# A change to a kernel

A Trainium2 kernel in raw Bass. Each change is traced through the code before it is run; then its result is given, and at the end why.

## The inputs

From the reference program:

~~~python
D_MODEL = 2048
BATCH = 1
SEQ = 256
DEPTH = 1
DEC_BATCH = 8
DEC_SEQ = 4
PAST_LEN = 2048
PAGE_SIZE = 128
D_MIX = D_MODEL
D_MLSTM = D_MIX // 2
N_HEADS = 4
HEAD_DIM = D_MLSTM // N_HEADS
D_CONV = D_MIX - D_MLSTM
CONV_WIDTH = 31
D_FF = 5632
CHUNK = 64
EPS = 1e-6
FFN_RES = 0.5
D_IN = 4 * D_MLSTM + 2 * D_CONV + 2 * N_HEADS
kernel_name = "hymba_mlstm_conformerconv_macaron_step"
_drawn_inputs = setup_inputs
def setup_inputs(seed: int = 0) -> dict:
    key = jax.random.key(seed)
    ks = iter(jax.random.split(key, 40))
    nrm = lambda shape, s: jax.random.normal(next(ks), shape, jnp.float32) * s
    gain = lambda shape: 1.0 + nrm(shape, 0.05)
    Lr = DEPTH
    b_f = jnp.broadcast_to(jnp.linspace(3.0, 6.0, N_HEADS, dtype=jnp.float32), (Lr, N_HEADS)) + nrm((Lr, N_HEADS), 0.01)
    return {
        "x_prompt": nrm((BATCH, SEQ, D_MODEL), 1.0),
        "x_sample": nrm((DEC_BATCH, DEC_SEQ, D_MODEL), 1.0),
        "state_mlstm_C": nrm((Lr, DEC_BATCH, N_HEADS, HEAD_DIM, HEAD_DIM), 0.1),
        "state_mlstm_n": nrm((Lr, DEC_BATCH, N_HEADS, HEAD_DIM), 0.1),
        "state_mlstm_m": nrm((Lr, DEC_BATCH, N_HEADS), 1.0),
        "state_conv": nrm((Lr, DEC_BATCH, CONV_WIDTH - 1, D_CONV), 0.5),
        "g_ffn1_pre": gain((Lr, D_MODEL)),
        "w_ffn1_gate": nrm((Lr, D_MODEL, D_FF), D_MODEL ** -0.5),
        "w_ffn1_up": nrm((Lr, D_MODEL, D_FF), D_MODEL ** -0.5),
        "w_ffn1_down": nrm((Lr, D_FF, D_MODEL), D_FF ** -0.5),
        "g_ffn1_post": gain((Lr, D_MODEL)),
        "g_mix_pre": gain((Lr, D_MODEL)),
        "w_in": nrm((Lr, D_MODEL, D_IN), D_MODEL ** -0.5),
        "b_igate": nrm((Lr, N_HEADS), 0.1),
        "b_fgate": b_f,
        "w_dw": nrm((Lr, CONV_WIDTH, D_CONV), CONV_WIDTH ** -0.5),
        "b_dw": nrm((Lr, D_CONV), 0.02),
        "g_conv_ln": gain((Lr, D_CONV)),
        "b_conv_ln": nrm((Lr, D_CONV), 0.02),
        "w_out": nrm((Lr, D_MIX, D_MODEL), D_MIX ** -0.5),
        "g_mix_post": gain((Lr, D_MODEL)),
        "g_ffn2_pre": gain((Lr, D_MODEL)),
        "w_ffn2_gate": nrm((Lr, D_MODEL, D_FF), D_MODEL ** -0.5),
        "w_ffn2_up": nrm((Lr, D_MODEL, D_FF), D_MODEL ** -0.5),
        "w_ffn2_down": nrm((Lr, D_FF, D_MODEL), D_FF ** -0.5),
        "g_ffn2_post": gain((Lr, D_MODEL)),
    }
def setup_inputs(seed=0):
    import zlib
    import numpy as np
    out = dict(_drawn_inputs(seed))
    spreads = {}
    factors = {'b_dw': 3.473, 'b_conv_ln': 7.614, 'g_ffn2_post': 3.455}
    for name, (base, spread) in spreads.items():
        noise = np.random.default_rng([zlib.crc32(name.encode()), seed]).standard_normal(out[name].shape)
        drawn = base * np.exp(spread * noise) if base else spread * noise
        out[name] = __import__('jax').numpy.asarray(drawn.astype(out[name].dtype))
    for name, factor in factors.items():
        out[name] = (out[name] * factor).astype(out[name].dtype)
    return out
~~~

## The kernel

This version passes the check below. Parts that the changes do not touch are left out, as marked.

~~~python
from contextlib import ExitStack
import concourse.bass as bass
import concourse.mybir as mybir
import numpy as np
F32 = mybir.dt.float32
F32R = mybir.dt.float32r
ALU = mybir.AluOpType
ACT = mybir.ActivationFunctionType
AX_X = mybir.AxisListType.X
P = 128
D_MODEL = 2048
D_FF = 5632
SEQ = 256
NB, NT = 8, 4
NS = NB * NT
TOK = SEQ + NS
H, DH = 4, 256
DC = DH // P
D_MLSTM = H * DH
D_CONV = D_MODEL - D_MLSTM
# ... lines 21 to 23 left out
XC = D_MODEL // P
CC = D_CONV // P
CH = 8
SLOTS = 4
PIECE = CH * P
FF_HALVES = (24, 20)
HEAD_TILES = 12
# ... lines 31 to 37 stand in the diff
FFN_TILES = sum(2 * n + XC for n in FF_HALVES)
GATE_P, GATE_T = FFN_PIECES, FFN_TILES
HEAD_P, HEAD_T = GATE_P + XC // CH, GATE_T + 1
OUT_P, OUT_T = HEAD_P + H * HEAD_TILES * XC // CH, HEAD_T + H * HEAD_TILES
FFN2_P, FFN2_T = OUT_P + XC * XC // CH, OUT_T + XC
PIECES = FFN2_P + FFN_PIECES
GAINS = ("g_ffn1_pre", "g_ffn1_post", "g_mix_pre", "g_mix_post", "g_ffn2_pre", "g_ffn2_post")
V_TAP = len(GAINS) * XC
V_BDW = V_TAP + CC * TAPS
V_GLN = V_BDW + CC
V_BLN = V_GLN + CC
VEC = V_BLN + CC
R_BM, R_EM, R_GK, R_WI, ROWS = 0, TOK, 2 * TOK, 3 * TOK, 3 * TOK + NS
# ... lines 51 to 53 left out
def at(base, per, i):
    return base if i is None else i * per + base
class Chain:
    def __init__(self, eng, sem):
        self.eng, self.sem, self.base, self.k, self.i, self.per = eng, sem, 0, 0, None, 0
    def link(self, ins):
        ins.then_inc(self.sem, 1)
        self.k += 1
        self.eng.wait_ge(self.sem, at(self.base + self.k, self.per, self.i))
# ... lines 63 to 67 left out
def hybrid_layer_kernel(nc, stream, x_in, vecs, gate_vec, c_in, n_in, conv_in,
                        y_out, cp_out, np_out, cs_out, ns_out, m_out, conv_out):
    with ExitStack() as ctx:
        def sb(name, shape, dt=F32):
            return ctx.enter_context(nc.sbuf_tensor(name, shape, dt))
        def sem(name):
            return ctx.enter_context(nc.semaphore(name))
        x = sb("x_res", [P, XC, TOK])
        xh = sb("xh", [P, XC, TOK], F32R)
# ... lines 77 to 79 left out
        vec = sb("vec", [P, VEC])
        ones = sb("ones", [P, P])
# ... lines 82 to 85 left out
        warm = sb("warm", [P, 8])
        sq = sb("sq", [P, 2, TOK])
        scr = sb("scr", [P, 7, TOK])
# ... lines 89 to 104 left out
        mh = place("mh", [P, D_MLSTM // P, TOK], F32R)
        ml = place("ml", [P, D_MLSTM // P, TOK], F32R)
        qkvo = place("qkvo", [P, 4, DC, TOK])
        yc = place("yc", [P, CC, TOK])
        c_at = arena[0]
        C = place("C", [P, NB, DC, DH])
# ... lines 111 to 119 left out
        bc = place("bc", [P, ROWS])
# ... lines 121 to 146 left out
        sq8 = qkvo[:, :, :, :].rearrange("p a b t -> p (a b) t")
        sg8 = C[:, :, :, :].rearrange("p b c e -> p (b c e)")[:, 0:CC * TOK].rearrange("p (c t) -> p c t", c=CC)
        bank = [ctx.enter_context(nc.psum_tensor(f"bank{i}", [P, 512], F32)) for i in range(8)]
        landed = [sem(f"piece_landed{s}") for s in range(SLOTS)]
        x_landed = [sem(f"x_landed{c}") for c in range(4)]
        vec_landed, small_landed = sem("vec_landed"), sem("small_landed")
        hi_ready = sem("hi_ready")
        lo_ready = [sem("lo_ready_even"), sem("lo_ready_odd")]
        piece_done = sem("piece_done")
        tile_evicted = sem("tile_evicted")
        consts_ready = sem("consts_ready")
        x_hi, x_ready, x_new = sem("x_hi"), sem("x_ready"), sem("x_new")
        sq_ready, ssq_added, ssq_clear = sem("sq_ready"), sem("ssq_added"), sem("ssq_clear")
        xsq_ready, xsq_sum, t_ready, rpost_ready = sem("xsq_ready"), sem("xsq_sum"), sem("t_ready"), sem("rpost_ready")
        norm_sum, norm_var, norm_sd = sem("norm_sum"), sem("norm_var"), sem("norm_sd")
        sig_ready, gated, h_f32, h_hi, h_ready = (sem("sig_ready"), sem("gated"), sem("h_f32"),
                                                  sem("h_hi"), sem("h_ready"))
        dve_chain, act_chain, pool_chain = sem("dve_chain"), sem("act_chain"), sem("pool_chain")
        pads_ready, az_ready, e_ready, e1_ready, ln_ready = (sem("pads_ready"), sem("az_ready"), sem("e_ready"),
                                                             sem("e1_ready"), sem("ln_ready"))
        args_ready, rows_ready, m_ready = sem("args_ready"), sem("rows_ready"), sem("m_ready")
        sel_ready, rowsT_done, bc_ready, col_ready = (sem("sel_ready"), sem("rowsT_done"), sem("bc_ready"),
                                                      sem("col_ready"))
        hist_landed, hist_ready, sigb_ready, u_ready = (sem("hist_landed"), sem("hist_ready"),
                                                        sem("sigb_ready"), sem("u_ready"))
        newc_ready, conv_done, ysum_added = sem("newc_ready"), sem("conv_done"), sem("ysum_added")
        w_exp, w_ready = sem("w_exp"), sem("w_ready")
        tr_done, tr_evicted, gkm_ready, qw_ready, den_ready = (
# ... lines 175 to 181 stand in the diff
                                                      sem("small_stored"))
        ln_sum, ln_mu, ln_cent, ln_sq, ln_sqsum, ln_var, ln_sd = (
            sem("ln_sum"), sem("ln_mu"), sem("ln_cent"), sem("ln_sq"), sem("ln_sqsum"), sem("ln_var"), sem("ln_sd"))
        ln_yn, ln_z, ln_sig, ln_silu, ln_hi, conv_ready = (
            sem("ln_yn"), sem("ln_z"), sem("ln_sig"), sem("ln_silu"), sem("ln_hi"), sem("conv_ready"))
        nn_ready = sem("nn_ready")
        block = ctx.enter_context(nc.Block())
        def gain(name, c):
            k = GAINS.index(name) * XC + c
            return vec[:, k:k + 1]
# ... lines 192 to 209 left out
        def _(sp):
            sp.dma_start(vec[:, :], vecs).then_inc(vec_landed, 16)
# ... lines 212 to 231 left out
        def _(pe):
            def tile_start(T, per, i):
                if i is not None or T >= 4:
                    pe.wait_ge(tile_evicted, at(T - 3, per, i))
            def piece_start(g, per, i):
                pe.wait_ge(lo_ready[g % 2], at(g // 2 + 1, per // 2, i))
# ... lines 238 to 244 left out
            def project(T, g, tper, gper, i, x_from=None, between=None):
                tile_start(T, tper, i)
                for n in range(XC // CH):
                    piece_start(g + n, gper, i)
                    for j in range(CH):
# ... lines 250 to 252 left out
                        last = multiply(T, g + n, j, k, xh, xl, k == 0, k == XC - 1)
                        if j == CH - 1:
                            last.then_inc(piece_done, 1)
                        if between is not None:
                            between(k)
            def project_two(T, g, x_from):
                tile_start(T, 0, None)
                tile_start(T + 1, 0, None)
                for n in range(XC // CH):
                    for j in range(CH):
                        k = n * CH + j
                        pe.wait_ge(x_ready, x_from + k + 1)
                        for t in range(2):
                            if j == 0:
                                piece_start(g + 2 * t + n, 0, None)
                            last = multiply(T + t, g + 2 * t + n, j, k, xh, xl, k == 0, k == XC - 1)
# ... lines 269 to 277 stand in the diff
                for f in range(tiles * n_chunks):
                    t, k = divmod(f, n_chunks)
                    if k == 0:
                        tile_start(T + t, tper, i)
                    if f % CH == 0:
                        piece_start(g + f // CH, gper, i)
                        pe.wait_ge(h_ready, h_from + min(n_chunks, k + CH))
                    last = multiply(T + t, g + f // CH, f % CH, k, hh, hl, k == 0, k == n_chunks - 1)
                    if f % CH == CH - 1:
                        last.then_inc(piece_done, 1)
# ... lines 288 to 322 left out
            def broadcast_rows(h):
                pe.wait_ge(args_ready, 1)
                pe.wait_ge(rows_ready, 4)
                pe.wait_ge(sel_ready, at(1, 1, h))
                pe.wait_ge(tile_evicted, at(HEAD_T + 1, HEAD_TILES, h))
# ... lines 328 to 337 left out
            def to_token_major(h):
                pe.wait_ge(tile_evicted, at(HEAD_T + 8, HEAD_TILES, h))
# ... lines 340 to 374 left out
            def scores(h):
                pe.wait_ge(col_ready, at(1, 1, h))
                pe.wait_ge(tile_evicted, at(HEAD_T + 10, HEAD_TILES, h))
# ... lines 378 to 382 left out
                mm.then_inc(sc_done, 1)
            def denominators(h):
                pe.wait_ge(st_ready, at(1, 1, h))
# ... lines 386 to 394 left out
                mm.then_inc(num_done, 1)
            def attend(h):
                pe.wait_ge(cu_evicted, at(NB + 1, NB + 1, h))
                for e in range(DC):
# ... lines 399 to 405 left out
                    pe.matmul(out[:, SEQ:TOK], qct[:, e * P:(e + 1) * P], ident[0:NS, 0:NS],
                              start=False, stop=True, skip_group_check=True).then_inc(num_done, 1)
            with pe.Fori(0, H) as h:
                def in_first_o(k):
                    if k == CH:
                        scores(h)
                    elif k > CH:
                        query_memory(h, k - CH - 1)
# ... lines 414 to 420 left out
                for q in range(HEAD_TILES):
                    project(HEAD_T + q, HEAD_P + 2 * q, HEAD_TILES, 2 * HEAD_TILES, h,
                            between=in_first_o if q == 10 else in_second_o if q == 11 else None)
                    if q == 4:
                        broadcast_rows(h)
                    if q == 8:
# ... lines 427 to 438 stand in the diff
                last.then_inc(piece_done, 1)
            def multiply_conv(T, g, j):
                out = bank[T % 4][:, 0:TOK]
                wh = whi[:, g % SLOTS, j * P:(j + 1) * P]
                wl = wlo[:, g % SLOTS, j * P:(j + 1) * P]
                pe.matmul(out, wh, xh[:, j, :], start=False, stop=False)
                pe.matmul(out, wh, xh[:, CC + j, :], start=False, stop=False)
                return pe.matmul(out, wl, xh[:, j, :], start=False, stop=(j == CH - 1))
# ... lines 447 to 464 stand in the diff
                    out_half(OUT_T + q, OUT_P + q, q, False, i)
                for q in range(4):
                    out_half(OUT_T + q, OUT_P + 4 + q, q, True, i)
            keep_warm(8)
            pe.wait_ge(ssq_added, SQ_BUFS + 2 * XC)
            column_sums(bank[4][:, 0:TOK], ssq[:, :])
            keep_warm(20)
# ... lines 472 to 475 left out
        def _(act):
            def split_hi(g, per=0, i=None):
                if g >= PIECES:
                    return
                act.wait_ge(landed[g % SLOTS], at(16 * (g // SLOTS + 1), 16 * per // SLOTS, i))
                if g >= SLOTS or i is not None:
                    act.wait_ge(piece_done, at(g - 3, per, i))
                act.activation(whi[:, g % SLOTS, :], raw[:, g % SLOTS, :], ACT.Copy).then_inc(hi_ready, 1)
            def norm_root(k, scale):
                act.activation(warm[:, k:k + 1], ones[:, 0:1], ACT.Sqrt)
                act.wait_ge(norm_var, k + 1)
                act.activation(scr[:, 6, :], scr[:, 5, :], ACT.Sqrt, scale=scale).then_inc(norm_sd, 1)
            def x_operands(g, pre, n_new, splits):
                for c in range(XC):
# ... lines 490 to 496 left out
                    act.activation(xh[:, c, :], x[:, c, :], ACT.Copy, scale=gain(pre, c)).then_inc(x_hi, 1)
                    if n_new is not None or c % 2:
                        act.activation(y[:, c, :], x[:, c, :], ACT.Square).then_inc(xsq_ready, 1)
            def ffn(g, T, f_from, sq_from, norm_at):
                for half, n in enumerate(FF_HALVES):
                    def body(i, first):
                        for jj in range(2):
# ... lines 504 to 516 left out
                            act.activation(scr[:, 2, :], scr[:, jj, :], ACT.Sigmoid).then_inc(sig_ready, 1)
# ... lines 518 to 532 left out
                    last = g + per * loops == PIECES
# ... lines 534 to 552 left out
            ffn(0, 0, 0, 0, 0)
            split_hi(GATE_P + 3)
            norm_root(1, 4.0)
            x_operands(GATE_P, "g_mix_pre", 0, NEXT_SPLITS)
            norm_root(2, 1.0)
            act.wait_ge(az_ready, 1)
            act.activation(scr[0:H, 3, :], scr[0:H, 2, :], ACT.Exp, scale=-1.0).then_inc(e_ready, 1)
# ... lines 560 to 572 stand in the diff
            with act.Fori(0, H) as h:
                for q in range(HEAD_TILES):
                    if q == 0:
                        act.wait_ge(hi_ready, at(HEAD_P + 5, 2 * HEAD_TILES, h))
                        act.dma_start(hist[:, :, :], conv_in[h]).then_inc(hist_landed, 16)
                    if q in (1, 3):
                        act.wait_ge(tile_evicted, at(HEAD_T + q + 1, HEAD_TILES, h))
                        act.activation(scr[:, 2, :], scr[:, 1, :], ACT.Sigmoid).then_inc(sigb_ready, 1)
                    if q == 1:
                        act.wait_ge(hist_landed, at(16, 16, h))
                        for j in range(2):
                            act.activation(up_dec(j, HIST), hist[:, j, :].rearrange("p (b w) -> p b w", b=NB),
                                           ACT.Copy).then_inc(hist_ready, 1)
                    if q in (2, 4):
# ... lines 587 to 590 left out
                        act.activation(newc[:, j, HIST:NEW_C].rearrange("p (b w) -> p b w", b=NB),
                                       up_dec(j, HIST, NT), ACT.Copy).then_inc(newc_ready, 1)
# ... lines 593 to 602 left out
                    if q == 5:
# ... lines 604 to 607 left out
                        act.activation(wt[0:NS, SEQ + P:SEQ + P + NS], bc[0:NS, R_BM + SEQ:R_BM + TOK], ACT.Exp,
                                       bias=cols[:, 0:1]).then_inc(w_exp, 1)
                    if q == 8:
# ... lines 611 to 613 left out
                        for b in range(NB):
                            last = act.activation(ksm[:, b, :], bank[7][0:NS, DH:2 * DH], ACT.Copy,
                                                  scale=gkm[:, b:b + 1])
                        last.then_inc(tr_evicted, 1)
                    if q == 9:
                        act.wait_ge(tr_done, at(3, 3, h))
                        act.activation(vtok[:, :, :].rearrange("p t e -> p (t e)"), bank[5][:, :], ACT.Copy)
                        for t in range(2):
                            last = act.activation(ktg[:, t, :], bank[6][:, t * DH:(t + 1) * DH], ACT.Copy,
                                                  scale=colc[:, 2 + t:3 + t])
                        last.then_inc(tr_evicted, 1)
                    if q == 11:
                        act.wait_ge(num_done, at(1, 3, h))
                        act.activation(scr[:, 2, :], bank[7][:, 0:TOK], ACT.Abs).then_inc(den_ready, 1)
                    if q in (10, 11):
                        o = q - 10
                        act.wait_ge(tile_evicted, at(HEAD_T + q + 1, HEAD_TILES, h))
                        act.activation(qkvo[:, 3, o, :], scr[:, o, :], ACT.Sigmoid).then_inc(osig_ready, 1)
                    if q == 10:
                        act.wait_ge(qc_done, at(1, 1, h))
                        act.activation(qct[:, :], bank[7][0:NS, 0:DH], ACT.Copy).then_inc(qc_evicted, 1)
# ... lines 635 to 641 stand in the diff
                    split_hi(HEAD_P + 2 * q + 5, 2 * HEAD_TILES, h)
                    split_hi(HEAD_P + 2 * q + 6, 2 * HEAD_TILES, h)
# ... lines 644 to 661 stand in the diff
                        split_hi(OUT_P + p + LOOK + 8 * i0, 8, i)
                    if p >= 4:
                        t = p - 4
                        act.wait_ge(tile_evicted, at(OUT_T + t + 1 + 4 * i0, 4, i))
                        n = XC + t + 4 * i0
                        act.wait_ge(ssq_added, at(SQ_BUFS + n - 1, 4, i))
                        act.activation(sq[:, n % 2, :], y[:, at(t + 4 * i0, 4, i), :], ACT.Square).then_inc(sq_ready, 1)
# ... lines 669 to 671 left out
            split_hi(FFN2_P + 3)
            norm_root(3, 1.0)
            x_operands(FFN2_P, "g_ffn2_pre", XC, NEXT_SPLITS)
# ... lines 675 to 677 left out
        def _(dve):
            chain = Chain(dve, dve_chain)
            link = chain.link
            def split_lo(g, per=0, i=None):
                if g % 2 or g >= PIECES:
                    return
                dve.wait_ge(hi_ready, at(g + 1, per, i))
                dve.tensor_tensor(wlo[:, g % SLOTS, :], raw[:, g % SLOTS, :], whi[:, g % SLOTS, :].bitcast(F32),
                                  ALU.subtract).then_inc(lo_ready[0], 1)
            def norm_factor(k, out):
# ... lines 688 to 691 left out
                ins = dve.reciprocal(out[:, :], scr[:, 6, :])
                if out is rpost:
                    ins.then_inc(rpost_ready, 1)
                else:
                    link(ins)
            def x_lo(pre, c, n_x):
                dve.wait_ge(x_hi, n_x + c + 1)
                dve.scalar_tensor_tensor(out=xl[:, c, :], in0=x[:, c, :], scalar=gain(pre, c),
                                         in1=xh[:, c, :].bitcast(F32), op0=ALU.mult, op1=ALU.subtract)\
                   .then_inc(x_ready, 1)
            def x_operands(g, pre, n_x, splits):
                for c in range(XC):
                    for p in splits:
                        if splits[p] == c:
                            split_lo(g + p)
# ... lines 707 to 721 stand in the diff
                theirs = 0
                for c in range(XC):
                    if c + 1 in mine:
                        if c + 1 > mine[0]:
                            dve.wait_ge(x_new, n_new + c - 1)
                        link(dve.tensor_tensor(scr[:, 4, :], y[:, c + 1, :], rpost[:, :], ALU.mult))
                    if c not in mine:
# ... lines 729 to 731 left out
                    dve.scalar_tensor_tensor(out=x[:, c, :], in0=t, scalar=gain(post, c),
                                             in1=x[:, c, :], op0=ALU.mult, op1=ALU.add).then_inc(x_new, 1)
            def square_tree(k, g):
                dve.wait_ge(xsq_ready, k)
                n = XC // 2
                while n:
                    ins = dve.tensor_tensor(y[:, 0:n, :], y[:, 0:n, :], y[:, n:2 * n, :], ALU.add)
# ... lines 739 to 745 left out
            def evict_scaled(T, tper, i, out, k=None):
                src = bank[T % 4][:, 0:TOK]
                if k is None:
                    ins = dve.tensor_tensor(out, src, rstd[:, :], ALU.mult)
                else:
                    ins = dve.scalar_tensor_tensor(out=out, in0=src, scalar=k, in1=rstd[:, :], op0=ALU.mult,
                                                   op1=ALU.mult)
                ins.then_inc(tile_evicted, 1)
                dve.wait_ge(tile_evicted, at(T + 1, tper, i))
            def ffn(g, T, f_from, norm_at):
                for half, n in enumerate(FF_HALVES):
                    def body(i, first):
                        for jj in range(2):
# ... lines 759 to 763 left out
                            dve.wait_ge(piece_done, at(g + 4 * jj + 2, 8, i))
# ... lines 765 to 769 left out
                            dve.wait_ge(piece_done, at(g + 4 * jj + 4, 8, i))
                            evict_scaled(T + 2 * jj + 1, 4, i, scr[:, 3, :])
                            dve.wait_ge(gated, at(f + 1, 2, i))
                            dve.tensor_tensor(scr[:, 4, :], scr[:, 5 + jj, :], scr[:, 3, :], ALU.mult).then_inc(h_f32, 1)
# ... lines 774 to 793 left out
            def down_body(g, T, tiles, n, per, i, half, d0):
                t = 0
                for p in range(per):
                    split_lo(g + p + LOOK, per, i)
                    if (p + 1) * CH >= (t + 1) * n:
                        dve.wait_ge(piece_done, at(g + p + 1, per, i))
# ... lines 800 to 803 left out
                        else:
                            ins = dve.tensor_tensor(out, src, out, ALU.add)
# ... lines 806 to 814 left out
            dve.wait_ge(piece_done, GATE_P + 2)
# ... lines 816 to 818 left out
            dve.tensor_tensor(g_f, gates[32:32 + H, 0:TOK], rstd[32:32 + H, :], ALU.mult).then_inc(tile_evicted, 1)
# ... lines 820 to 827 left out
            dve.tensor_scalar(g_e, g_e, 1.0, None, ALU.add).then_inc(e1_ready, 1)
# ... lines 829 to 833 left out
            for k in range(2):
                dve.tensor_copy(padded(lfb, k), compact(g_lf, k))
                last = dve.tensor_copy(padded(lfm, k), compact(g_lf, k))
# ... lines 837 to 839 left out
            for k in range(2):
                dve.tensor_tensor(compact(rows[:, R_BM:R_BM + TOK], k), padded(bsum, k), padded(mrun, k), ALU.subtract)
                last = dve.tensor_tensor(compact(rowc[:, :], k), padded(igp, k), padded(bsum, k), ALU.subtract)
# ... lines 843 to 848 left out
            dve.tensor_tensor(g_in[:, 0:NS].rearrange("h (b t) -> h b t", b=NB), bm_dec,
                              m0.broadcast_to([H, NB, NT]), ALU.add).then_inc(args_ready, 1)
# ... lines 851 to 853 left out
            def conv_taps(j, a, b):
                acc_p = scr[:, 3, 0:SEQ]
                acc_d = scr[:, 3, SEQ:TOK].rearrange("p (b t) -> p b t", b=NB)
                for k in range(a, b):
                    w = wcur[:, j, k:k + 1]
                    if k == 0:
                        dve.tensor_scalar(acc_p, up_prompt(j, SEQ), w, bcur[:, j:j + 1], ALU.mult, ALU.add)
                        ins = dve.tensor_scalar(acc_d, up_dec(j, NT), w, bcur[:, j:j + 1], ALU.mult, ALU.add)
                    else:
                        dve.scalar_tensor_tensor(out=acc_p, in0=up_prompt(j, SEQ, k), scalar=w, in1=acc_p,
                                                 op0=ALU.mult, op1=ALU.add)
# ... lines 865 to 871 stand in the diff
                for q in range(HEAD_TILES):
                    if q < 11:
                        split_lo(HEAD_P + 2 * q + 4, 2 * HEAD_TILES, h)
                    if q < 10:
# ... lines 876 to 881 stand in the diff
                        dve.tensor_copy(bcur[:, :], vec[:, bass.ds(h * 2 + V_BDW, 2)])
                        dve.tensor_scalar(sel[:, :], ones[0:H, :], ident[0:H, bass.ds(h, 1)], None,
                                          ALU.mult).then_inc(sel_ready, 1)
                        dve.wait_ge(sel_ready, at(1, 1, h))
                    elif q == 1:
                        evict_scaled(T, HEAD_TILES, h, scr[:, 1, :])
                    elif q == 2:
                        dve.wait_ge(u_ready, at(1, 2, h))
                        evict_scaled(T, HEAD_TILES, h, scr[:, 0, :])
                        conv_taps(0, 0, 8)
                    elif q == 3:
                        evict_scaled(T, HEAD_TILES, h, scr[:, 1, :])
                        conv_taps(0, 8, 16)
                    elif q in (4, 5):
                        evict_scaled(T, HEAD_TILES, h, k_[:, q - 4, :], DH ** -0.5)
# ... lines 897 to 907 left out
                        else:
                            dve.tensor_copy(yc[:, h * 2, :], scr[:, 3, :]).then_inc(conv_done, 1)
# ... lines 910 to 914 left out
                    elif q in (8, 9):
# ... lines 916 to 918 left out
                        else:
                            dve.wait_ge(bc_ready, at(2, 2, h))
                            wi = bc[:, R_WI:ROWS].rearrange("p (b t) -> p b t", b=NB)
                            for c in range(DC):
                                last = dve.tensor_tensor(
                                    qw[c], qkvo[:, 0, c, SEQ:TOK].rearrange("p (b t) -> p b t", b=NB), wi, ALU.mult)
                            link(last)
                            for c in range(DC):
                                last = dve.tensor_tensor(
# ... lines 928 to 931 left out
                            last.then_inc(qw_ready, 1)
                            conv_taps(1, 20, TAPS)
                            dve.tensor_copy(yc[:, h * 2 + 1, :], scr[:, 3, :]).then_inc(conv_done, 1)
                            dve.wait_ge(conv_done, at(2, 2, h))
                    elif q == 10:
                        dve.wait_ge(sc_done, at(1, 1, h))
# ... lines 938 to 940 left out
                        dve.tensor_tensor(st[0:NS, n:n + NS], bank[4][0:NS, n:n + NS], wt[0:NS, n:n + NS],
                                          ALU.mult).then_inc(st_ready, 1)
                        dve.wait_ge(piece_done, at(HEAD_P + 2 * q + 2, 2 * HEAD_TILES, h))
                        evict_scaled(T, HEAD_TILES, h, scr[:, 0, :])
                        for b in range(NB + 1):
                            dve.wait_ge(cu_done, at(b + 1, NB + 1, h))
                            src = bank[5 + b % 2][:, :]
                            if b < NB:
                                Cb = C[:, b, :, :].rearrange("p c e -> p (c e)")
                                g_st = bc[:, R_WI + b * NT + NT - 1:R_WI + (b + 1) * NT]
                                dve.scalar_tensor_tensor(out=Cb, in0=Cb, scalar=g_st, in1=src, op0=ALU.mult,
                                                         op1=ALU.add).then_inc(cu_evicted, 1)
                            else:
                                dve.wait_ge(stored, at(48, 48, h))
# ... lines 955 to 960 stand in the diff
                        link(dve.tensor_reduce(nred[:, :, :].rearrange("p c b -> p (c b)"),
                                               scr[:, 5:7, SEQ:TOK].rearrange("p c (b t) -> p c b t", b=NB), AX_X,
                                               ALU.add))
                        g_st = bc[:, R_WI:ROWS].rearrange("p (b t) -> p b t", b=NB)[:, :, NT - 1:NT]
                        for c in range(DC):
                            last = dve.tensor_tensor(scr[:, 3, c * NB:(c + 1) * NB],
                                                     n0[:, bass.ds(h, 1), c, :].rearrange("p o b -> p (o b)"),
                                                     g_st.rearrange("p b t -> p (b t)"), ALU.mult)
                        link(last)
                        dve.tensor_tensor(nns[:, bass.ds(h, 1), :, :].rearrange("p o c b -> p (o c b)"),
# ... lines 971 to 1011 stand in the diff
                        split_lo(OUT_P + p + LOOK, 8, i)
                    if p >= 4:
                        t = p - 4
                        dve.wait_ge(piece_done, at(OUT_P + p + 1, 8, i))
                        dve.tensor_copy(y[:, at(t, 4, i), :], bank[(OUT_T + t) % 4][:, 0:TOK]).then_inc(tile_evicted, 1)
            dve.wait_ge(stored, 32 + 48 * H)
# ... lines 1018 to 1028 left out
        def _(pool):
            def split_lo(g, per=0, i=None):
                if g % 2 == 0 or g >= PIECES:
                    return
                pool.wait_ge(hi_ready, at(g + 1, per, i))
                pool.tensor_tensor(wlo[:, g % SLOTS, :], raw[:, g % SLOTS, :], whi[:, g % SLOTS, :].bitcast(F32),
                                   ALU.subtract).then_inc(lo_ready[1], 1)
# ... lines 1036 to 1040 left out
            def add_sq(n, per=0, i=None):
                pool.wait_ge(sq_ready, at(n + 1, per, i))
                pool.tensor_tensor(ssq[:, :], ssq[:, :], sq[:, n % 2, :], ALU.add).then_inc(ssq_added, 1)
                pool.wait_ge(ssq_added, at(SQ_BUFS + n + 1, per, i))
            def times_rpost(n_new, c):
                if n_new + c >= 4:
                    pool.wait_ge(x_new, n_new + c - 3)
                pool.tensor_tensor(scr[:, c % 4, :], y[:, c, :], rpost[:, :], ALU.mult).then_inc(t_ready, 1)
# ... lines 1049 to 1052 left out
            def ffn(g, T, f_from, sq_from, k):
                for half, n in enumerate(FF_HALVES):
                    def body(i, first):
                        for jj in range(2):
# ... lines 1057 to 1065 left out
                            pool.tensor_tensor(scr[:, 5 + jj, :], scr[:, jj, :], scr[:, 2, :], ALU.mult).then_inc(gated, 1)
# ... lines 1067 to 1092 left out
            pool.memset(ones[:, :], 1.0).then_inc(ssq_added, SQ_BUFS)
# ... lines 1094 to 1096 left out
            for c in range(XC):
# ... lines 1098 to 1100 left out
                if c % 2 == 0:
                    pool.wait_ge(x_landed[c // 4], 16)
                    pool.tensor_tensor(y[:, c, :], x[:, c, :], x[:, c, :], ALU.mult).then_inc(xsq_ready, 1)
# ... lines 1104 to 1129 left out
            with pool.Fori(0, H) as h:
                for q in range(HEAD_TILES):
# ... lines 1132 to 1140 left out
                    if q == 6:
                        pool.wait_ge(w_exp, at(1, 1, h))
                        pool.wait_ge(tile_evicted, at(HEAD_T + 6, HEAD_TILES, h))
# ... lines 1144 to 1152 left out
                        pool.tensor_tensor(scr[:, 6, :], qkvo[:, 1, 1, :], bc[:, R_GK:R_GK + TOK], ALU.mult)\
                            .then_inc(kg_ready, 1)
                        pool.affine_select(out=dec, in_=dec, compare_op=ALU.is_ge, fill=0.0, base=0,
                                           pattern=[[-NT, NB], [0, NT]], channel_multiplier=1).then_inc(w_ready, 1)
                    if q in (6, 11):
                        j = 0 if q == 6 else 1
                        pool.wait_ge(conv_done, at(j + 1, 2, h))
# ... lines 1160 to 1179 stand in the diff
                        split_lo(OUT_P + p + LOOK, 8, i)
                    if p >= 4:
                        add_sq(XC + p - 4, 4, i)
            out_body(None)
            with pool.Fori(1, XC // 4) as i:
                out_body(i)
            split_lo(FFN2_P + 3)
# ... lines 1187 to 1264 left out
~~~

## The check

Each version is built for the chip and then run in the instruction-level simulator with its race detector on. The run must end, and the outputs must be finite and agree with the reference within bounds. A version can fail by a data race, a semaphore race, a deadlock, NaN or inf, wrong values, a read of memory that it has not written, or a refusal by the build. The simulator fills memory that was never written with NaN and refuses most reads of bytes that still belong to an earlier tile. The race detector takes semaphore waits and drains, with what follows from them, as order. Queue order serves between TensorE's matmuls and transposes, except in the row-tile case below; on another engine it does not order a compute instruction's write after an earlier compute instruction's read, whatever the distance. It also counts as data races, when nothing orders them, two engines on one PSUM bank and 32-partition quadrant, reads included; two matmuls from different row tiles of one tiling mode into one bank and quadrant; and two Pool instructions in which different Q7 cores both read or both write the same 16 partitions, the cores being counted from each operand's start partition. A wait on an engine's compute instruction covers its earlier compute instructions. Most reads of SBUF or PSUM bytes last written under another tensor's name are refused, padding included.

## Change 1, to the kernel above

~~~diff
--- before.py
+++ after.py
@@ -31,7 +31,7 @@
 LOOK = 3
 SQ_BUFS = 2
 START_SPLITS = {0: 0, 1: 1, 2: 2, 3: 6, 4: 10}
-NEXT_SPLITS = {4: 14}
+NEXT_SPLITS = {4: 11}
 UP_PIECES = [2 * n * XC // CH for n in FF_HALVES]
 DOWN_PIECES = [XC * n // CH for n in FF_HALVES]
 FFN_PIECES = sum(UP_PIECES) + sum(DOWN_PIECES)
@@ -175,7 +175,8 @@
             sem("tr_done"), sem("tr_evicted"), sem("gkm_ready"), sem("qw_ready"), sem("den_ready"))
         qc_done, qc_evicted, cu_done, cu_evicted = (sem("qc_done"), sem("qc_evicted"), sem("cu_done"),
                                                     sem("cu_evicted"))
-        sc_done, st_ready, num_done, hm_num = sem("sc_done"), sem("st_ready"), sem("num_done"), sem("hm_num")
+        sc_done, st_ready, num_done, rden_ready, ro_ready = (sem("sc_done"), sem("st_ready"), sem("num_done"),
+                                                             sem("rden_ready"), sem("ro_ready"))
         osig_ready, hm_ready, hm_hi, mix_ready, kg_ready, kg_read = (
             sem("osig_ready"), sem("hm_ready"), sem("hm_hi"), sem("mix_ready"), sem("kg_ready"), sem("kg_read"))
         c_landed, stored, out_stored, small_stored = (sem("c_landed"), sem("c_stored"), sem("out_stored"),
@@ -269,9 +270,9 @@
                             if t == 0 and n == 0 and j == CH - 1:
                                 last.then_inc(piece_done, 1)
                 last.then_inc(piece_done, 3)
-            def keep_warm(n):
+            def keep_warm(n, out=bank[5]):
                 for _ in range(n):
-                    pe.matmul(bank[5][:, 0:P], ones[:, :], ones[:, :], start=True, stop=True)
+                    pe.matmul(out[:, 0:P], ones[:, :], ones[:, :], start=True, stop=True)
             def column_sums(out, src):
                 pe.matmul(out, ones[:, :], src, start=True, stop=True).then_inc(norm_sum, 1)
             def down(T, g, per_tile, tiles, n_chunks, tper, gper, i, h_from):
@@ -427,12 +428,10 @@
                         to_token_major(h)
                     if q == 11:
                         attend(h)
-            def out_half(T, g, q, lo, i, conv_from=None):
+            def out_half(T, g, q, lo, i):
                 piece_start(g, 8, i)
                 for j in range(CH):
                     if lo:
-                        if conv_from is not None:
-                            pe.wait_ge(conv_ready, conv_from + j + 1)
                         last = multiply_conv(T, g, j)
                     else:
                         last = multiply(T, g, j, j, mh, ml, j == 0, False)
@@ -447,18 +446,27 @@
             pe.wait_ge(ysum_added, 2 * H)
             pe.wait_ge(st_ready, H)
             pe.matmul(bank[4][:, 0:TOK], ones[:, :], ysum, start=True, stop=True).then_inc(ln_sum, 1)
+            tile_start(OUT_T, 0, None)
+            keep_warm(14, bank[OUT_T % 4])
             pe.wait_ge(mix_ready, 2 * H)
             for q in range(4):
                 tile_start(OUT_T + q, 0, None)
                 out_half(OUT_T + q, OUT_P + q, q, False, None)
-                if q == 0:
-                    pe.wait_ge(hm_num, 2 * H)
+                if q == 1:
+                    pe.wait_ge(hm_ready, 2 * H)
                     for c in range(CC):
                         pe.wait_ge(ln_sq, c + 1)
                         mm = pe.matmul(bank[5][:, 0:TOK], ones[:, :], sq8[:, c, :], start=(c == 0), stop=(c == CC - 1))
                     mm.then_inc(ln_sqsum, 1)
-            for q in range(4):
-                out_half(OUT_T + q, OUT_P + 4 + q, q, True, None, 0 if q == 0 else None)
+            for j in range(CH):
+                pe.wait_ge(conv_ready, j + 1)
+                for q in range(2):
+                    if j == 0:
+                        piece_start(OUT_P + 4 + q, 0, None)
+                    last = multiply_conv(OUT_T + q, OUT_P + 4 + q, j)
+            last.then_inc(piece_done, 2)
+            for q in range(2, 4):
+                out_half(OUT_T + q, OUT_P + 4 + q, q, True, None)
             with pe.Fori(1, XC // 4) as i:
                 for q in range(4):
                     tile_start(OUT_T + q, 4, i)
@@ -560,13 +568,13 @@
             split_hi(HEAD_P + 3)
             act.wait_ge(e1_ready, 1)
             act.activation(scr[0:H, 4, :], scr[0:H, 3, :], ACT.Ln).then_inc(ln_ready, 1)
+            split_hi(HEAD_P + 4)
             act.wait_ge(args_ready, 1)
             for k in range(2):
                 act.activation(compact(rows[:, R_EM:R_EM + TOK], k), padded(mrun, k), ACT.Exp, scale=-1.0)\
                    .then_inc(rows_ready, 1)
             act.activation(rows[:, R_GK:R_GK + TOK], scr[0:H, 6, :], ACT.Exp).then_inc(rows_ready, 1)
             act.activation(rows[:, R_WI:ROWS], scr[0:H, 0, 0:NS], ACT.Exp).then_inc(rows_ready, 1)
-            split_hi(HEAD_P + 4)
             act.wait_ge(m_ready, 1)
             act.dma_start(m_out[:, 0:NT], mout[:, 0:NT]).then_inc(stored, 16)
             act.dma_start(m_out[:, NT:1 + NB], mout[:, NT:1 + NB]).then_inc(stored, 16)
@@ -635,7 +643,7 @@
                     if q == 11:
                         for e in range(DC):
                             act.wait_ge(hm_ready, at(e + 1, 2, h))
-                            act.activation(mh[:, h * DC + e, :], scr[:, 4 + e, :], ACT.Copy).then_inc(hm_hi, 1)
+                            act.activation(mh[:, h * DC + e, :], scr[:, e, :], ACT.Copy).then_inc(hm_hi, 1)
                         act.wait_ge(cu_evicted, at(NB + 1, NB + 1, h))
                         act.dma_start(cs_out[h], C[:, :, :, :]).then_inc(stored, 16)
                         act.dma_start(cp_out[h], cpr[:, :, :]).then_inc(stored, 16)
@@ -644,18 +652,21 @@
             for c in range(CC):
                 act.wait_ge(ln_cent, c + 1)
                 act.activation(sq8[:, c, :], yc[:, c, :], ACT.Square).then_inc(ln_sq, 1)
+            split_hi(OUT_P + 5)
+            act.activation(warm[:, 6:7], ones[:, 0:1], ACT.Sqrt)
             act.wait_ge(ln_var, 1)
             act.activation(scr[:, 6, :], scr[:, 5, :], ACT.Sqrt).then_inc(ln_sd, 1)
             act.wait_ge(stored, 32 + 48 * H)
-            for c in range(CC):
-                act.wait_ge(ln_yn, c + 1)
-                act.activation(sg8[:, c, :], yc[:, c, :], ACT.Sigmoid, scale=vec[:, V_GLN + c:V_GLN + c + 1],
-                               bias=vec[:, V_BLN + c:V_BLN + c + 1]).then_inc(ln_sig, 1)
-            for c in range(CC):
-                act.wait_ge(ln_silu, c + 1)
-                act.activation(xh[:, c, :], yc[:, c, :], ACT.Copy).then_inc(ln_hi, 1)
-            for p in range(5, 7):
-                split_hi(OUT_P + p)
+            for c in range(CC + 1):
+                if c == 5:
+                    split_hi(OUT_P + 6)
+                if c < CC:
+                    act.wait_ge(ln_yn, c + 1)
+                    act.activation(sg8[:, c, :], yc[:, c, :], ACT.Sigmoid, scale=vec[:, V_GLN + c:V_GLN + c + 1],
+                                   bias=vec[:, V_BLN + c:V_BLN + c + 1]).then_inc(ln_sig, 1)
+                if c:
+                    act.wait_ge(ln_silu, c)
+                    act.activation(xh[:, c - 1, :], yc[:, c - 1, :], ACT.Copy).then_inc(ln_hi, 1)
             def out_body(i, i0):
                 for p in range(8):
                     if i is not None or p >= 4:
@@ -707,15 +718,13 @@
                     x_lo(pre, c, n_x)
             def residual(g, post, pre, n_x, n_new):
                 for c in range(XC + 1):
-                    for p in NEXT_SPLITS:
-                        if NEXT_SPLITS[p] == c:
-                            split_lo(g + p)
                     if c < XC:
                         dve.wait_ge(t_ready, n_new + c + 1)
                         dve.scalar_tensor_tensor(out=x[:, c, :], in0=scr[:, c % 4, :], scalar=gain(post, c),
                                                  in1=x[:, c, :], op0=ALU.mult, op1=ALU.add).then_inc(x_new, 1)
                     if c:
                         x_lo(pre, c - 1, n_x)
+                split_lo(g + 4)
             def last_residual(post, n_new):
                 dve.wait_ge(rpost_ready, 3)
                 mine = range(2, XC, 3)
@@ -865,7 +874,7 @@
                         ins = dve.scalar_tensor_tensor(out=acc_d, in0=up_dec(j, NT, k), scalar=w, in1=acc_d,
                                                        op0=ALU.mult, op1=ALU.add)
                     link(ins)
-            HEAD_LINKS = 67
+            HEAD_LINKS = 66
             with dve.Fori(0, H) as h:
                 chain.enter(h, HEAD_LINKS)
                 k_, v_ = qkvo[:, 1, :, :], qkvo[:, 2, :, :]
@@ -876,6 +885,7 @@
                         dve.wait_ge(piece_done, at(HEAD_P + 2 * q + 2, 2 * HEAD_TILES, h))
                     T = HEAD_T + q
                     if q == 0:
+                        dve.wait_ge(rows_ready, 4)
                         evict_scaled(T, HEAD_TILES, h, scr[:, 0, :])
                         dve.tensor_copy(wcur[:, :, :].rearrange("p c t -> p (c t)"),
                                         vec[:, bass.ds(h * (2 * TAPS) + V_TAP, 2 * TAPS)])
@@ -955,6 +965,17 @@
                                 dve.tensor_copy(cpr[:, :, :].rearrange("p c e -> p (c e)"), src)\
                                    .then_inc(cu_evicted, 1)
                         split_lo(HEAD_P + 2 * q + 6, 2 * HEAD_TILES, h)
+                    else:
+                        dve.wait_ge(den_ready, at(1, 1, h))
+                        link(dve.tensor_tensor(scr[:, 2, :], scr[:, 2, :], bc[:, R_EM:R_EM + TOK], ALU.max))
+                        dve.reciprocal(scr[:, 2, :], scr[:, 2, :]).then_inc(rden_ready, 1)
+                        dve.wait_ge(piece_done, at(HEAD_P + 2 * q + 2, 2 * HEAD_TILES, h))
+                        evict_scaled(T, HEAD_TILES, h, scr[:, 1, :])
+                        for e in range(DC):
+                            dve.wait_ge(num_done, at(e + 2, 3, h))
+                            dve.wait_ge(ro_ready, at(e + 1, 2, h))
+                            dve.tensor_tensor(scr[:, e, :], bank[5 + e][:, 0:TOK], qkvo[:, 3, e, :], ALU.mult)\
+                                .then_inc(hm_ready, 1)
                         dve.wait_ge(kg_ready, at(1, 1, h))
                         dve.tensor_reduce(nnp[:, bass.ds(h, 1), :].rearrange("p o c -> p (o c)"),
                                           scr[:, 5:7, 0:SEQ], AX_X, ALU.add)
@@ -971,41 +992,35 @@
                                           scr[:, 3, 0:DC * NB], nred[:, :, :].rearrange("p c b -> p (c b)"), ALU.add)\
                            .then_inc(nn_ready, 1)
                         dve.wait_ge(nn_ready, at(1, 1, h))
-                    else:
-                        dve.wait_ge(den_ready, at(1, 1, h))
-                        link(dve.tensor_tensor(scr[:, 2, :], scr[:, 2, :], bc[:, R_EM:R_EM + TOK], ALU.max))
-                        link(dve.reciprocal(scr[:, 2, :], scr[:, 2, :]))
-                        dve.wait_ge(piece_done, at(HEAD_P + 2 * q + 2, 2 * HEAD_TILES, h))
-                        evict_scaled(T, HEAD_TILES, h, scr[:, 1, :])
-                        for e in range(DC):
-                            dve.wait_ge(num_done, at(e + 2, 3, h))
-                            dve.tensor_tensor(scr[:, 4 + e, :], bank[5 + e][:, 0:TOK], scr[:, 2, :], ALU.mult)\
-                                .then_inc(hm_num, 1)
                         for e in range(DC):
                             dve.wait_ge(hm_hi, at(e + 1, 2, h))
-                            dve.tensor_tensor(ml[:, h * DC + e, :], scr[:, 4 + e, :],
+                            dve.tensor_tensor(ml[:, h * DC + e, :], scr[:, e, :],
                                               mh[:, h * DC + e, :].bitcast(F32), ALU.subtract).then_inc(mix_ready, 1)
+                        dve.wait_ge(mix_ready, at(2, 2, h))
             chain.leave(H)
             dve.wait_ge(ln_sum, 1)
-            link(dve.tensor_scalar(scr[:, 0, :], bank[4][:, 0:TOK], 1.0 / D_CONV, None, ALU.mult))
+            link(dve.tensor_scalar(scr[:, 3, :], bank[4][:, 0:TOK], 1.0 / D_CONV, None, ALU.mult))
             for c in range(CC):
-                dve.tensor_tensor(yc[:, c, :], yc[:, c, :], scr[:, 0, :], ALU.subtract).then_inc(ln_cent, 1)
+                dve.tensor_tensor(yc[:, c, :], yc[:, c, :], scr[:, 3, :], ALU.subtract).then_inc(ln_cent, 1)
+            split_lo(OUT_P + 4)
             dve.wait_ge(ln_sqsum, 1)
             dve.tensor_scalar(scr[:, 5, :], bank[5][:, 0:TOK], 1.0 / D_CONV, EPS, ALU.mult, ALU.add)\
                .then_inc(ln_var, 1)
             dve.wait_ge(ln_sd, 1)
-            link(dve.reciprocal(scr[:, 1, :], scr[:, 6, :]))
-            for c in range(CC):
-                dve.tensor_tensor(yc[:, c, :], yc[:, c, :], scr[:, 1, :], ALU.mult).then_inc(ln_yn, 1)
-                dve.wait_ge(ln_yn, c + 1)
-                dve.tensor_scalar(sq8[:, c, :], yc[:, c, :], vec[:, V_GLN + c:V_GLN + c + 1],
-                                  vec[:, V_BLN + c:V_BLN + c + 1], ALU.mult, ALU.add).then_inc(ln_z, 1)
-            split_lo(OUT_P + 4)
-            for c in range(CC):
-                dve.wait_ge(ln_hi, c + 1)
-                dve.tensor_tensor(xh[:, CC + c, :], yc[:, c, :], xh[:, c, :].bitcast(F32), ALU.subtract)\
-                   .then_inc(conv_ready, 1)
-            split_lo(OUT_P + 6)
+            link(dve.reciprocal(scr[:, 4, :], scr[:, 6, :]))
+            for c in range(CC + 2):
+                if c == 6:
+                    split_lo(OUT_P + 6)
+                if c < CC:
+                    dve.tensor_tensor(yc[:, c, :], yc[:, c, :], scr[:, 4, :], ALU.mult).then_inc(ln_yn, 1)
+                    dve.wait_ge(ln_yn, c + 1)
+                    dve.tensor_scalar(sq8[:, c, :], yc[:, c, :], vec[:, V_GLN + c:V_GLN + c + 1],
+                                      vec[:, V_BLN + c:V_BLN + c + 1], ALU.mult, ALU.add).then_inc(ln_z, 1)
+                if c >= 2:
+                    k = c - 2
+                    dve.wait_ge(ln_hi, k + 1)
+                    dve.tensor_tensor(xh[:, CC + k, :], yc[:, k, :], xh[:, k, :].bitcast(F32), ALU.subtract)\
+                       .then_inc(conv_ready, 1)
             def out_body(i):
                 for p in range(8):
                     if i is not None or p >= 4:
@@ -1160,20 +1175,20 @@
                         pool.tensor_tensor(ysum, ysum, yc[:, h * 2 + j, :], ALU.add).then_inc(ysum_added, 1)
                         pool.wait_ge(ysum_added, at(j + 1, 2, h))
                     if q == 11:
+                        pool.wait_ge(rden_ready, at(1, 1, h))
                         for e in range(DC):
-                            pool.wait_ge(hm_num, at(e + 1, 2, h))
                             pool.wait_ge(osig_ready, at(e + 1, 2, h))
-                            pool.tensor_tensor(scr[:, 4 + e, :], scr[:, 4 + e, :], qkvo[:, 3, e, :], ALU.mult)\
-                                .then_inc(hm_ready, 1)
+                            pool.tensor_tensor(qkvo[:, 3, e, :], qkvo[:, 3, e, :], scr[:, 2, :], ALU.mult)\
+                                .then_inc(ro_ready, 1)
                     split_lo(HEAD_P + 2 * q + 5, 2 * HEAD_TILES, h)
             pool.wait_ge(nn_ready, H)
             pool.dma_start(ns_out, nns[:, :, :, :]).then_inc(small_stored, 16)
             pool.dma_start(np_out, nnp[:, :, :]).then_inc(small_stored, 16)
+            split_lo(OUT_P + 5)
             for c in range(CC):
                 pool.wait_ge(ln_sig, c + 1)
                 pool.wait_ge(ln_z, c + 1)
                 pool.tensor_tensor(yc[:, c, :], sq8[:, c, :], sg8[:, c, :], ALU.mult).then_inc(ln_silu, 1)
-            split_lo(OUT_P + 5)
             def out_body(i):
                 for p in range(8):
                     if i is not None or p >= 4:
~~~

### Trace

1. The diff, in order:
- `NEXT_SPLITS` moves 14 to 11.
- Semaphore `hm_num` becomes `rden_ready` and `ro_ready`.
- `keep_warm` takes a bank.
- `out_half` loses its conv wait.
- PE's output start: 14 warm matmuls, square sums after q=1, and conv halves 0 and 1 interleaved over j.
- ACT: `split_hi(HEAD_P + 4)` goes ahead of the row exps.
- ACT: `mh` is read from `scr[:, e]`.
- ACT: splits `OUT_P+5` and `OUT_P+6` move, a warm Sqrt is added, and sigmoid and copy are interleaved.
- DVE: `residual` splits `g+4` last.
- DVE: `HEAD_LINKS` is 66, and `rows_ready` is waited for at q=0.
- DVE: the n reduction moves from q=10 to q=11, and the hm arithmetic is redone.
- DVE: layernorm uses scr 3 and 4 and is pipelined.
- Pool: `qkvo[:,3,e]` is scaled in place, and `split_lo(OUT_P + 5)` comes earlier.

2. Numbers. An FFN has 96+80+48+40 = 264 pieces and 2*44+32 = 120 tiles. `GATE_P` = 264, `HEAD_P` = 266, `OUT_P` = 362, `FFN2_P` = 394. `HEAD_T` = 121 and `OUT_T` = 169, whose bank is 1.

3. `NEXT_SPLITS`. `split_hi(g+4)` at c=11 waits for `piece_done` g+1. Piece g ends at k=7 and needs `x_ready` up to x_from+8, which ACT's c=7 feeds before c=11. For `FFN2_P` `project_two` posts `last.then_inc(piece_done, 1)` at t=0, n=0, j=7, and for `GATE_P` `project` posts it at n=0, j=7, so the wait is met. DVE now issues it after c=16, and no x operand depends on it. No cycle.

4. Chain count. The n reduction keeps its links. The old branch linked the max and the reciprocal. The new one links only the max, because the reciprocal posts `rden_ready`. 67-1 = 66 agrees.

5. New hm path. Does it stall? ACT posts `den_ready` after Abs. DVE does the max and reciprocal, then evicts tile 11 before waiting for `ro_ready`. ACT's second sigmoid needs that eviction, and Pool needs `osig_ready` 2 and `rden_ready` 1. Every one precedes DVE's `ro_ready` wait, so the order is acyclic. The value num * (sigmoid/den) equals the old (num/den) * sigmoid.

6. Are `scr[:,0]` and `scr[:,1]` overwritten too early? They hold the sigmoid inputs. Pool waits for `osig_ready` e+1 before `ro_ready` e+1, so ACT has read slot e when DVE writes it. ACT then copies into `mh`, DVE waits for `hm_hi` and subtracts. The next head's evict into scr 0 follows `dve.wait_ge(mix_ready, at(2, 2, h))`: 2 for h=0, 8 for h=3. That closes DVE's own write after read.

7. `scr[:,2]` is read by Pool. ACT rewrites it in the next head after `tile_evicted` HEAD_T+2, which DVE posts after its `ro_ready` waits. The in-place `qkvo[:,3,e]` is read by DVE and in the next head rewritten by ACT at q=10 (e=0) and q=11 (e=1) behind later evictions. Pool touches SBUF only, and the DVE product has one PSUM input; both are legal by the Trainium skill's PSUM page.

8. n reduction at q=11. It reads scr 5 and 6, which hm no longer writes. Pool rewrites them at q=6 of the next head after `tile_evicted` HEAD_T+6. Scratch `scr[:, 3, 0:16]` follows the conv copy, whose `conv_done` was waited for. `nn_ready` still reaches H.

9. Bank 5. PE's square sums wait for `hm_ready` 8, posted by the DVE instructions that read banks 5 and 6. The warm matmuls write bank 1 after `tile_start(169)`, meaning `tile_evicted` 166: tile 165, the bank's last user, is evicted. The following q=0 accumulation begins with start at j=0. No bank collision.

10. Conv halves. Each j writes two banks, 1 and 2, and each accumulation ends with stop at j=7. `last.then_inc(piece_done, 2)` moves the count from OUT_P+4 to OUT_P+6. DVE's evictions wait for OUT_P+5 and OUT_P+6, so neither is early. Piece OUT_P+5 needs Pool's lo half, now issued before its silu loop, after ACT's hi split, which needs `piece_done` OUT_P+2. That comes after q=1 and before PE's `ln_sq` wait, so it closes.

11. Deeper splits. In the last head ACT makes hi splits up to OUT_P+4, which needs OUT_P+1, thus `mix_ready` 8. DVE reaches that after `hm_hi`, posted earlier in ACT's q=11. DVE's lo OUT_P+4 follows all `ln_cent` posts, so ACT's squares can run. ACT's OUT_P+6 at c=5 needs OUT_P+3, from q=2, which does not wait for conv. DVE at c=6 waits for that split having served `ln_yn` 6; ACT at c=5 needs nothing from DVE's c=6. No deadlock.

12. Layernorm loop. For c=0: DVE posts yn and z, ACT the sigmoid, Pool writes yc after both, ACT at c=1 copies to xh 0, and DVE at c=2 posts `conv_ready` 1. For c=5, DVE handles k=3 and ACT's c=4 gave `ln_hi` 4. At the end, ACT c=8 gives `ln_hi` 8 and DVE c=9 gives `conv_ready` 8. `xh` was last read by PE before `ln_sum`. sq8 is overwritten after `ln_sqsum`, and its aliases in qkvo were consumed before `ln_cent`. The mean in scr 3 follows the `nn_ready` wait. scr 4 is no longer hm storage.

13. The early `split_hi(HEAD_P + 4)` waits for `piece_done` 267. PE's piece 266 needs no rows. DVE's split of HEAD_P+4 no longer implies that the exps have finished, yet q=0 overwrites `scr[:,0]`, read by the `R_WI` exp. `dve.wait_ge(rows_ready, 4)` precedes that eviction and closes it.

14. A second dependent: ACT's `act.wait_ge(hi_ready, at(HEAD_P + 5, ...))` before the `hist` DMA. At h=0 it used to cover the exps and no longer does. This matters only if `hist` shares bytes with `mrun`, `rows` or the exp inputs. Their placement is in left-out lines, as are any `hi_ready` waits on sp. For h≥1 the awaited split is the last one of q=11, after the previous head's hist reads, so that part stands. No printed line shows an overlap.

15. `warm[:, 6:7]` is inside eight columns, and the printed roots use lower columns. `ones` is long since written. No printed user of `hm_num` remains.

16. Forecast: the riskiest new access is the reuse of scr 0 and 1 for hm, closed by `ro_ready` and the `mix_ready` wait. The row exps are closed by `rows_ready`, and the h=0 hist DMA is the only residue, resting on an unseen layout. The version is expected to pass.

Verdict before the run: it passes the check (chance of passing: 77 in 100).

### Result

The version passed the check.

## Why change 1 passed

A near version failed with a data race:

~~~text
RaceCondition: Single-core race (core 0)
WRITE(scr) without proper synchronization with prior op WRITE(scr) which is DVE instruction #424, but this WRITE is only synchronized with DVE instructions through #421.
Prior Instruction I-7043 : DVE TensorTensor out=[dt.float32@scr_set:[[2016, 4], [1, 32]]] in=[dt.float32@rows_65_set+256:[[896, 4], [1, 32]], dt.float32@gv_84_set+2:[[10, 4], [1, 8], [0, 4]]] op=AluOpType.add  update:S[args_ready]++1
[cut]
~~~

From that version to this one:

~~~diff
--- before.py
+++ after.py
@@ -886,4 +886,5 @@
                     T = HEAD_T + q
                     if q == 0:
+                        dve.wait_ge(rows_ready, 4)
                         evict_scaled(T, HEAD_TILES, h, scr[:, 0, :])
                         dve.tensor_copy(wcur[:, :, :].rearrange("p c t -> p (c t)"),
@@ -996,4 +997,5 @@
                             dve.tensor_tensor(ml[:, h * DC + e, :], scr[:, e, :],
                                               mh[:, h * DC + e, :].bitcast(F32), ALU.subtract).then_inc(mix_ready, 1)
+                        dve.wait_ge(mix_ready, at(2, 2, h))
             chain.leave(H)
             dve.wait_ge(ln_sum, 1)
~~~

The weakest place is `scr[:, 0, :]` at the first head. ACT's `split_hi(HEAD_P + 4)` used to follow the four row exps, so DVE's `split_lo` at q=0, waiting for `hi_ready` 271, also learned that those exps, and the `args_ready` write they wait for, had finished. The change puts that split ahead of `act.wait_ge(args_ready, 1)`, so the inherited order is gone.

In the near version the prior instruction is the DVE add that posts `args_ready`, on 4 partitions and 32 elements at the start of `scr`. The message does not name the later write. It is likely DVE's q=0 `evict_scaled(T, HEAD_TILES, h, scr[:, 0, :])`.

`dve.wait_ge(rows_ready, 4)` restores the chain: DVE add, `args_ready`, ACT exps, `rows_ready`, eviction. The rule is the check's: semaphore waits and what follows from them count as order, while DVE queue order does not.

The second added line, `dve.wait_ge(mix_ready, at(2, 2, h))`, orders DVE's reads of `scr[:, e, :]` before its next writes there. The printed message does not concern it, and a version lacking only that line was not run.

On a chip. No chip run of this version is shown, and a pass in the simulator leaves that open.

The trace in hindsight. The forecast was right. Step 13 decided it: it found that the earlier split stops implying the exps and closed this with `rows_ready`. It named only the exp's read of `scr[:,0]`; the message adds the earlier DVE write under `args_ready`, which the same wait covers through ACT. Step 6 closed the other differing line. Step 14 rested on left-out placement and possible left-out waits on sp; the pass settles in the simulator that the first `hist` DMA meets no fault there.

To carry over. When a split or other posting instruction moves ahead of work on its engine, list the waits on its semaphore and check which later writes, same-engine ones included, relied on it to cover that work.
